# A change to a kernel

A Trainium2 kernel in Tile. Each change is traced through the code before it is run; then its result is given, and at the end why.

## The inputs

From the reference program:

~~~python
D_MODEL = 1024
BATCH = 1
SEQ = 1024
DEPTH = 1
DEC_BATCH = 8
DEC_SEQ = 1
PAST_LEN = 256
PAGE_SIZE = 128
N_HEADS = 16
HEAD_DIM = 64
KV_HEADS = 4
Q_PER_KV = N_HEADS // KV_HEADS
ATTN_SCALE = HEAD_DIM ** -0.5
IDX_HEADS = 8
IDX_DIM = 64
IDX_SCALE = IDX_DIM ** -0.5
IDX_W_SCALE = IDX_HEADS ** -0.5
TOPK_MAX = 256
QBLK = 128
D_SGU = D_MODEL
SGU_GROUPS = 8
SGU_CH = D_SGU // SGU_GROUPS
CHUNK = 128
D_FF = 4 * D_MODEL
PLE_DIM = 256
EPS = 1e-6
IN_SPLITS = (N_HEADS * HEAD_DIM, KV_HEADS * HEAD_DIM, KV_HEADS * HEAD_DIM,
             IDX_HEADS * IDX_DIM, IDX_DIM, IDX_HEADS, D_SGU, D_SGU, D_MODEL, D_MODEL)
IN_WIDTH = sum(IN_SPLITS)
kernel_name = "dsa_gmlp_gated_hybrid_step"
_first_inputs = setup_inputs
_narrow_inputs = setup_inputs
~~~

The reference program's inputs, by name, type and shape:

~~~text
x_prompt: float32 [1, 1024, 1024]
x_sample: float32 [8, 1, 1024]
cache_k: float32 [1, 20, 128, 4, 64]
cache_v: float32 [1, 20, 128, 4, 64]
cache_kidx: float32 [1, 20, 128, 64]
page_table: int32 [8, 2]
p_prompt: float32 [1, 1, 1024, 256]
p_sample: float32 [1, 8, 1, 256]
g_mix: float32 [1, 1024]
w_in: float32 [1, 1024, 6216]
g_q: float32 [1, 64]
g_k: float32 [1, 64]
g_sgu: float32 [1, 1024]
w_s: float32 [1, 8, 128, 128]
b_s: float32 [1, 8, 128]
w_o: float32 [1, 1024, 1024]
g_ffn: float32 [1, 1024]
w_up: float32 [1, 1024, 4096]
w_down: float32 [1, 4096, 1024]
g_ple: float32 [1, 1024]
w_pg: float32 [1, 1024, 1024]
w_p: float32 [1, 256, 1024]
~~~

## The kernel

This version passes the check below. Parts that the changes do not touch are left out, as marked.

~~~python
from contextlib import ExitStack
import concourse.bass as bass
import concourse.tile as tile
from concourse import mybir
from concourse._compat import with_exitstack
from concourse.masks import make_identity
F32 = mybir.dt.float32
F32R = mybir.dt.float32r
I32 = mybir.dt.int32
AF = mybir.ActivationFunctionType
ALU = mybir.AluOpType
PSUM = bass.MemoryType.PSUM
DRAM = bass.MemoryType.DRAM
P = 128
D = 1024
S = 1024
NB = 8
T = S + NB
G = T // 3
KC = D // P
NT = S // P
HQ = 16
HKV = 4
HD = 64
HI = 8
PAST = 256
NPG = 2
LD = PAST + 1
TOPK = 256
TOPK_D = 64
FFB = 8
TH = T // 2
TQ = T // 4
# ... lines 34 to 39 stand in the diff
LEAD = 3
AHEAD = {"q": -800.0, "k": -800.0, "v": -800.0, "ga": -800.0, "vb": -800.0, "u": -1500.0}
GROUP_NS = 3530.0
TAKEN = -3.2e38
FUTURE = -3.0e38
BETWEEN = -3.1e38
HIDE = -1e30
GROUPS = [(0, G), (G, 2 * G), (2 * G, 3 * G)]
LATE = [(TOPK, TOPK + (T - TOPK) // 2), (TOPK + (T - TOPK) // 2, T)]
class Counted:
    def __init__(self, eng, count):
        self._eng, self._count = eng, count
    def __getattr__(self, name):
        fn = getattr(self._eng, name)
        def call(*args, **kw):
            self._count(name, args, kw)
            return fn(*args, **kw)
        return call
@with_exitstack
def step_kernel(ctx, tc, xT, pT, w_in, w_o, w_up, w_down, w_pg, w_p, gv, gqk, wsT, b_s,
                cache_k, cache_v, cache_ki, pages, yT, kT, kiT, v_nat, vn_nat, vnsT):
    nc = tc.nc
    act, pool, sp = nc.scalar, nc.gpsimd, nc.sync
    clock = {"pe": 0.0, "dve": 0.0, "pump": False}
    def columns(ap):
        n = 1
        for d in ap.shape[1:]:
            n *= d
        return n
    def count_pe(name, args, kw):
        if name == "transpose":
            clock["pe"] += 108.0
        else:
            n = columns(args[2])
            clock["pe"] += n / 2.4 + 3.0 if args[2].dtype == F32R else max(n / 0.6, 215.0)
    def count_dve(name, args, kw):
        out = kw.get("in_values") if name == "match_replace" else kw.get("in_") if name == "max" else None
        if out is None:
            out = kw["out"] if "out" in kw else args[0]
        if not clock["pump"]:
            clock["dve"] = max(clock["dve"], clock["pe"])
        clock["dve"] += 1.05 * columns(out) + 70.0
    pe, dve = Counted(nc.tensor, count_pe), Counted(nc.vector, count_dve)
    cst = ctx.enter_context(tc.tile_pool(name="cst", bufs=1))
    big = ctx.enter_context(tc.tile_pool(name="slots", bufs=1))
    sml = ctx.enter_context(tc.tile_pool(name="small", bufs=1))
    ps = ctx.enter_context(tc.tile_pool(name="ps", bufs=1, space=PSUM))
    drm = ctx.enter_context(tc.tile_pool(name="drm", bufs=1, space=DRAM))
    ctx.enter_context(tc.manual_schedule())
    def slot(name, shape=(P, T), dt=F32):
        return big.tile(list(shape), dt, name=name, tag="s", bufs=NSLOT)
    def part(name):
        return big.tile([P, G], F32, name=name, tag="part", bufs=3)
    def wide(name, dt=F32):
        return big.tile([P, KC, T], dt, name=name, tag="wide", bufs=1)
    def small(name, shape, dt=F32, bufs=1):
        return sml.tile(list(shape), dt, name=name, tag=name, bufs=bufs)
    def bank(name):
        return ps.tile([P, 512], F32, name=name, tag="mm", bufs=4)
    def bank2(name):
        return ps.tile([P, 1024], F32, name=name, tag="big", bufs=2)
    mm = pe.matmul
    deferred = []
    background = []
    def later(n, fn):
        deferred.append([n, fn])
    def pump(ahead):
        clock["pump"] = True
        while background and clock["dve"] < clock["pe"] + GROUP_NS + ahead:
            try:
                if next(background[0]) is None:
                    break
            except StopIteration:
                background.pop(0)
        clock["pump"] = False
    paced = []
    tiny = []
    def drip():
        if tiny:
            tiny.pop(0)()
    def tick(ahead=None):
        for gen in list(paced):
            if next(gen, None) is None:
                paced.remove(gen)
        due = []
        for d in deferred:
            d[0] -= 1
            if d[0] <= 0:
                due.append(d)
        for d in due:
            deferred.remove(d)
            d[1]()
        while tiny:
            drip()
        if ahead is not None:
            pump(ahead)
    def flush():
        while deferred or tiny:
# ... lines 138 to 144 stand in the diff
    pauses = (w_in.shape[0], at_pg)
    raws, halves = {}, {}
    at = [0]
    def load_weight(n):
        if n < len(plan) and n not in raws:
            src, k, _ = plan[n]
            raws[n] = slot("wraw", [P, k, P])
            sp.dma_start(out=raws[n], in_=src)
    def split_weight(n):
        if n < len(plan) and n not in halves:
            load_weight(n)
            _, k, eng = plan[n]
            hi = slot("whi", [P, k, P], F32R)
            lo = slot("wlo", [P, k, P], F32R)
            act.copy(hi, raws[n])
            eng.tensor_tensor(out=lo, in0=raws[n], in1=hi.bitcast(F32), op=ALU.subtract)
            halves[n] = (hi, lo)
    def weight():
        n = at[0]
        at[0] += 1
        split_weight(n)
        if n + 1 not in pauses:
            split_weight(n + 1)
            if n + 2 not in pauses:
                load_weight(n + 2)
        return halves.pop(n)
    def dense(A, groups=GROUPS, W=None, base=0):
        hi, lo = W or weight()
        n = len(A[0])
        for a, b in groups:
            p = bank("acc")
            for k in range(n):
                for w, x in ((hi, A[0]), (hi, A[1]), (lo, A[0])):
                    mm(p[:, :b - a], w[:, base + k, :], x[k][:, a:b],
                       start=(k == 0 and w is hi and x is A[0]), stop=(k == n - 1 and w is lo))
            yield a, b, p[:, :b - a]
    def dense_in_step(A, jobs, hook=None, lag=0, ks=range(KC)):
        n = len(A[0])
        for step in range(n + lag * (len(jobs) - 1)):
            for j, ((hi, lo), groups, outs) in enumerate(jobs):
                at_ = step - lag * j
                if not 0 <= at_ < n:
                    continue
                k = ks[at_]
                for w, x in ((hi, A[0]), (hi, A[1]), (lo, A[0])):
                    for (a, b), p in zip(groups, outs):
                        mm(p[:, :b - a], w[:, k, :], x[k][:, a:b],
                           start=(at_ == 0 and w is hi and x is A[0]), stop=(at_ == n - 1 and w is lo))
            if hook:
                hook(step)
        return [[(a, b, p[:, :b - a]) for (a, b), p in zip(groups, outs)] for _, groups, outs in jobs]
# ... lines 196 to 200 left out
    def token_sums(sq, sel, then, make, wait):
        p = make("hst")
        for j in range(4):
            mm(p[32 * j:32 * j + 32, :QT], sel, sq[:, 2 * P * j:2 * P * j + QT], start=True, stop=True)
# ... lines 205 to 215 left out
    def inv_rms(sq, n, name, then, make=bank2, wait=later):
        r = small(name, [P, NT + 1])
        pool.memset(r, 1.0)
        def power(prompt, new):
            dve.tensor_scalar(by_pairs(r[:, :NT]), prompt[:, :, :, 0], 1.0 / n, EPS, op0=ALU.mult, op1=ALU.add)
            dve.tensor_scalar(r[:NB, NT:], new[:, 0:1], 1.0 / n, EPS, op0=ALU.mult, op1=ALU.add)
            pool.tensor_tensor(out=r, in0=r, in1=half[:, :NT + 1], op=ALU.pow)
            then(r)
        token_sums(sq, ones, power, make, wait)
# ... lines 225 to 234 left out
    def across(out, col):
        n = col.shape[0]
# ... lines 237 to 239 left out
    x0s = [slot("x0") for _ in range(KC)]
    sp.dma_start(out=raws[0][:, :FIRST], in_=w_in[0][:, :FIRST])
# ... lines 242 to 246 left out
    sp.dma_start(out=raws[0][:, FIRST:], in_=w_in[0][:, FIRST:])
# ... lines 248 to 265 left out
    for _ in range(WARM):
# ... lines 267 to 272 left out
    def square_input(k):
        if k % 2:
            act.activation(x0s[k], x0s[k], AF.Square)
# ... lines 276 to 279 left out
    for k in range(KC):
# ... lines 281 to 283 left out
        xh.append(h)
        xl.append(l)
# ... lines 286 to 294 left out
    for k in range(1, KC):
        dve.tensor_tensor(out=accsq, in0=accsq, in1=x0s[k], op=ALU.add)
# ... lines 297 to 358 left out
    def index_pages():
# ... lines 360 to 364 left out
        dve.tensor_scalar(idx, pf[:, :NB * NPG], float(P), pf[:, NB * NPG:], op0=ALU.mult, op1=ALU.add)
# ... lines 366 to 372 left out
    at[0] = 2
    qb = bank2("acc2")
    both = dense_in_step(X, [(halves.pop(0), GROUPS, [bank("acc") for _ in GROUPS]),
                             (halves.pop(1), LATE, [qb[:, :512], qb[:, 512:]])], lag=LAG)
# ... lines 377 to 381 left out
    paced.append(pages_)
# ... lines 383 to 398 left out
    def score_tiles(tiles):
        behind = None
        n = 0
        for i in tiles:
            L = (i + 1) * P
            mask[i] = m = mask_tile(i)
            for h in range(HI):
# ... lines 406 to 414 left out
                def behind(m=m, rl=rl, h=h, i=i, L=L):
                    if h == 0:
                        dve.tensor_scalar(m, rl, wi[:, i, h:h + 1], None, op0=ALU.mult)
                    else:
                        dve.scalar_tensor_tensor(out=m, in0=rl, scalar=wi[:, i, h:h + 1], in1=m,
                                                 op0=ALU.mult, op1=ALU.add)
                    if h == HI - 1:
                        pool.affine_select(out=m[:, L - P:], in_=m[:, L - P:], pattern=[[-1, P]],
                                           compare_op=ALU.is_ge, fill=FUTURE, base=0, channel_multiplier=1)
                        scored.add(i)
# ... lines 425 to 437 left out
    def take_tiles(tiles):
        while not all(i in scored for i in tiles):
            yield None
        for _ in range(TOPK // 8):
# ... lines 442 to 447 left out
        for i in tiles:
            dve.tensor_scalar(mask[i], mask[i], BETWEEN, HIDE, op0=ALU.is_gt, op1=ALU.mult)
            done.add(i)
        yield 1
    paced.append(score_tiles(range(2, NT)))
# ... lines 453 to 459 left out
    def head_scale(sq, f, then=None):
        def sums():
            pool.memset(f, 1.0)
            token_sums(sq, pair, factor, bank, later)
        def factor(prompt, new):
# ... lines 465 to 467 left out
            dve.tensor_scalar(f, f, 1.0 / HD, EPS, op0=ALU.mult, op1=ALU.add)
# ... lines 469 to 473 left out
        later(2, sums)
# ... lines 475 to 477 left out
    def square_heads(c, sq, a, b, p):
        act.activation(sq[:, a:b], p, AF.Square)
        if b == T:
            act.copy(dq[:, c, :], p[:, S - a:])
    for c in range(KC):
        qs, sq = [slot("qs", dt=F32R) for _ in range(2)], slot("sq")
        for a, b, p in dense(X):
            split_heads(qs, a, b, p, lambda: square_heads(c, sq, a, b, p))
# ... lines 486 to 488 left out
        head_scale(sq, s_q[:, c])
    dks = [None, None]
    def key_block(c, kr, sq):
# ... lines 492 to 520 left out
        head_scale(sq, f, spread)
    for c in range(HKV // 2):
        kr, sq = slot("kr"), slot("sq")
        for a, b, p in dense(X):
            act.copy(kr[:, a:b], p)
            act.activation(sq[:, a:b], p, AF.Square)
            tick(AHEAD["k"])
        key_block(c, kr, sq)
    vts = []
    vdec = small("vdec", [NB, HKV * HD])
    def value_block(c, vr):
# ... lines 532 to 535 left out
        vts.append(vt)
# ... lines 537 to 553 left out
    def decode():
        while pages_ in paced:
# ... lines 556 to 581 left out
        while len(paced) > 1 or deferred:
# ... lines 583 to 588 left out
        for b in range(NB + 1):
            if b:
                mm(lg[:NB * HI, :LD], zqi[:, b - 1].rearrange("p a c -> p (a c)"), kbs.pop(b - 1),
# ... lines 592 to 618 left out
        zqs = [slot("zq", [P, NB, NB * HQ]) for _ in range(2)]
# ... lines 620 to 643 left out
        for b in range(NB + 1):
            if b:
                kb = kbs.pop(b - 1)
# ... lines 647 to 663 left out
        dve.tensor_tensor_reduce(out=pr, in0=sd[:, :LD], in1=dm, scale=1.0, scalar=FUTURE, op0=ALU.add,
# ... lines 665 to 690 left out
        for n in range(2):
            for step in range(-1, NPG):
                for j in range(4):
                    b = 4 * n + j
                    rows = slice(b * HQ, (b + 2) * HQ)
                    if step < 0:
                        w, v = pnt[:, rows], vdec
                    else:
                        w, v = ptd[:, step * P:][:, rows], pgs[b - b % 2][:, (b % 2) * 2 + step, :]
                    mm(po[32 * j:32 * j + 32, n * PAST:(n + 1) * PAST], w, v, start=(step < 0),
                       stop=(step == NPG - 1), skip_group_check=True)
# ... lines 702 to 707 left out
        for _ in range(4):
# ... lines 709 to 719 left out
    paced.append(decode())
    project_values()
    for g in range(NT):
# ... lines 723 to 727 left out
        pool.tensor_scalar(sg, sg, 0.5, 0.5, op0=ALU.mult, op1=ALU.add)
# ... lines 729 to 731 left out
    for g in range(NT):
        vb = vba[:, g, :]
        sq = vacc if g == 0 else slot("sq")
        for a, b, p in dense(X):
            dve.tensor_tensor(out=vb[:, a:b], in0=p, in1=R[:, a:b], op=ALU.mult)
            act.activation(vb[:, a:b], vb[:, a:b], AF.Gelu_apprx_tanh)
            act.activation(sq[:, a:b], vb[:, a:b], AF.Square)
            act.activation(vb[:, a:b], vb[:, a:b], AF.Copy, scale=gvt[:, 1, g:g + 1])
            tick(AHEAD["vb"])
        if g:
            pool.tensor_tensor(out=vacc, in0=vacc, in1=sq, op=ALU.add)
# ... lines 743 to 774 left out
    def mix_out(g, vn):
# ... lines 776 to 779 left out
        dve.scalar_tensor_tensor(out=mx[:, :S].rearrange("p (n t) -> p n t", t=P),
                                 in0=p.rearrange("p (n t) -> p n t", t=P), scalar=0.5,
                                 in1=bh[:, g, :].unsqueeze(1).to_broadcast([P, NT, P]),
                                 op0=ALU.mult, op1=ALU.add)
        dve.tensor_scalar(mx[:, S:], vnd[:, g, :], w00[:, g:g + 1], bh[:, g, 0:1], op0=ALU.mult, op1=ALU.add)
# ... lines 785 to 792 left out
    def load_queries(i):
        qsts[i] = [slot("qst", [P, KC, P], F32R) for _ in range(2)]
# ... lines 795 to 804 left out
    def sgu_gate(g, groups=GROUPS, W=None):
        u, mx = us.pop(g), mixed.pop(g)
        for a, b, p in dense(X, groups, W):
# ... lines 808 to 810 left out
            dve.scalar_tensor_tensor(out=mx[:, a:b], in0=sg, scalar=1.0, in1=mx[:, a:b],
                                     op0=ALU.add, op1=ALU.mult)
# ... lines 813 to 833 left out
    while paced:
# ... lines 835 to 845 left out
    class Op:
        def __init__(self, eng, ns, fn, deps=(), prio=0.0, lag=0.0):
# ... lines 848 to 851 left out
            self.end = None
            self.on = None
            ops.append(self)
        def start(self, n, free):
            t = free[self.eng[n]]
            for d in self.deps:
                t = max(t, d.end + d.lag + (LAT if d.on != self.eng[n] else 0.0 if d.on == "PE" else LAT2))
            return t
    def emit():
        free = dict.fromkeys(engines, 0.0)
        todo = list(ops)
        while todo:
            ready = []
            for o in todo:
                if any(d.end is None for d in o.deps):
                    continue
                e, t, n = min((o.start(n, free) + o.ns[n], o.start(n, free), n) for n in range(len(o.eng)))
                ready.append((t, o.prio, len(ready), o, e, n))
            first = min(r[0] for r in ready)
            best = min((r for r in ready if r[0] <= first + SLACK), key=lambda r: (r[1], r[0]) if SLACK else r[:2])
            t, _, _, o, e, n = best
            o.end, o.on = e, o.eng[n]
# ... lines 874 to 878 left out
    for a, b in GROUPS[NG:]:
        rest = {}
        def project(eng, k, a, b, rest):
            if k == 0:
                rest["p"] = bank("acc")
# ... lines 884 to 892 left out
        def times(eng, a, b, rest):
            eng.scalar_tensor_tensor(out=mx_last[:, a:b], in0=rest["sg"], scalar=1.0, in1=mx_last[:, a:b],
                                     op0=ALU.add, op1=ALU.mult)
# ... lines 896 to 906 left out
    for tiles in pairs:
        rounds = [i for i in tiles if i not in done]
        if rounds:
            gen = takers[tiles]
            for _ in range(left(tiles)):
# ... lines 912 to 921 left out
    def unit_ops(n, i, c):
# ... lines 923 to 944 left out
        def masked(eng, h):
# ... lines 946 to 950 left out
            env["p"].append(s)
            eng.tensor_tensor_reduce(out=s, in0=env["sc", h][:, :L], in1=mask[i], scale=1.0, scalar=FUTURE,
                                     op0=ALU.add, op1=ALU.max, accum_out=env["mx"][:, h:h + 1])
# ... lines 954 to 962 left out
        some = 2 if L <= 512 else 1
        for h0 in range(0, 4, some):
# ... lines 965 to 968 left out
            s_ops.append(so)
            for h in hs:
                mo = Op("DVE", 1.06 * L + 60, lambda e, h=h: masked(e, h), [so, back3, taken.get(i)], prio)
                bo = Op("DVE", 75.0, lambda e, h=h: bias(e, h), [mo], prio)
                exps.append(Op("ACT", 1.06 * L + 240, lambda e, h=h: exponential(e, h), [bo], prio))
            s_used.append(mo)
# ... lines 975 to 1007 left out
        for j in range(i + 1):
            to = Op("PE", 430.0, lambda e, j=j: turn(e, j),
                    exps + [t_ops[-1] if t_ops else None, t_used[-2] if len(t_used) >= 2 else None], prio + T_LAST)
            t_ops.append(to)
            ko = Op(("ACT", "DVE"), (500.0, 620.0), lambda e, j=j: keep(e, j),
                    [to, pv_ops[-3] if len(pv_ops) >= 3 else None], prio - 0.5)
            t_used.append(ko)
            pv_ops.append(Op("PE", 460.0, lambda e, j=j: values(e, j),
                             [ko, gt, pv_ops[-1] if pv_ops else None], prio))
        lasts.append(t_ops[-1])
        def merge(eng):
            eng.tensor_tensor(out=env["g2"], in0=env["po"][:, :256].rearrange("p (a t) -> p a t", a=2),
                              in1=env["g2"], op=ALU.mult)
        def add(eng):
            eng.tensor_tensor(out=m[:, 2 * c:2 * c + 2, cols], in0=env["g2"], in1=env["ms"], op=ALU.add)
        mg = Op("DVE", 340.0, merge, [pv_ops[-1]], prio - 0.5)
        ends.append(Op("Pool", 700.0, add, [mg], prio))
    for n, (i, c) in enumerate(units):
        if i not in q_ops:
            query_ops(i, [lasts[n - 4]] if n >= 4 else [], n - 8.0)
        unit_ops(n, i, c)
    def new_rows(eng):
        ga, ms = small("gad", [P, KC, NB]), small("msd", [P, KC, NB])
        sp.dma_start(out=ga, in_=sga_d[:, :, S:])
        sp.dma_start(out=ms, in_=msgu_d[:, :, S:])
        eng.tensor_tensor(out=od, in0=od, in1=ga, op=ALU.mult)
        eng.tensor_tensor(out=m[:, :, S:], in0=od, in1=ms, op=ALU.add)
    new = Op("Pool", 500.0, new_rows, [lasts[2], gated_out], 2.0)
    Op("SP", 60.0, lambda e: load_weight(at[0]), [lasts[-8]], 0.0)
    mh, ml = [None] * KC, [None] * KC
    def m_hi(eng, k):
        mh[k] = slot("mh", dt=F32R)
        eng.copy(mh[k], m[:, k, :])
    def m_lo(eng, k):
        ml[k] = slot("ml", dt=F32R)
        eng.tensor_tensor(out=ml[k], in0=m[:, k, :], in1=mh[k].bitcast(F32), op=ALU.subtract)
    sw = Op("ACT", 950.0, lambda e: split_weight(at[0]), [lasts[-5]], len(units) - 5.0, lag=1000.0)
    for k in range(KC):
        done_ = [e for e, (i, c) in zip(ends, units) if c == k // 2] + [new]
        hi = Op("ACT", 960.0, lambda e, k=k: m_hi(e, k), done_ + [sw], len(units) - 4.0 + k // 2 + 1.5)
        Op("DVE", 1150.0, lambda e, k=k: m_lo(e, k), [hi], len(units) - 4.0 + k // 2 + 1.5)
    emit()
    x1_d = drm.tile([P, KC, T], F32, name="x1_d")
    W0 = weight()
    x1a = wide("x1")
    x1 = [x1a[:, k, :] for k in range(KC)]
    for k in range(KC):
        sp.dma_start(out=x1[k], in_=xT[k])
    def in_step(A, hook=None, W=None, ks=range(KC)):
        return dense_in_step(A, [(W or weight(), GROUPS, [bank("acc") for _ in GROUPS])], hook, ks=ks)[0]
    class Norm:
        def __init__(self, gi, name, x):
            self.gi, self.name, self.x = gi, name, x
# ... lines 1061 to 1074 stand in the diff
        def keep(self, r):
            self.r = r
        def hook(self, k):
            if k == 3:
                inv_rms(self.acc, D, "r_" + self.name, self.keep, wait=lambda n, fn: setattr(self, "turn", fn))
            if k == 4:
                self.turn()
            if k == KC - 1:
                self.R = along_tokens(self.r, "R_" + self.name)
    def by_halves(ap):
        return ap.rearrange("p (s c) -> p s c", s=2)
    class Pair:
        def __init__(self, name, one):
            self.one = one
            if one:
                t = bank2(name)
                self.at = [t[:, 512 * s:512 * s + TQ] for s in range(2)]
                self.all = by_halves(t)[:, :, :TQ]
            else:
                self.at = [bank(name)[:, :TQ] for _ in range(2)]
        def views(self, *aps):
            if self.one:
                return [(self.all, *map(by_halves, aps))]
            return [(self.at[s], *(ap[:, TQ * s:TQ * s + TQ] for ap in aps)) for s in range(2)]
        def to(self, out, first):
            for p, o in self.views(out):
                if first:
                    act.copy(o, p)
                else:
                    dve.tensor_tensor(out=o, in0=p, in1=o, op=ALU.add)
        def plus(self, out, other):
            for p, o, x in self.views(out, other):
                dve.tensor_tensor(out=o, in0=p, in1=x, op=ALU.add)
    xop = {}
    xg = {}
    def scale(k):
        if k == KC - 1:
            xg[k] = slot("xg")
        else:
            xg[k] = x1[k]
        act.activation(xg[k], x1[k], AF.Copy, scale=gvt[:, 2, k:k + 1])
    def quarter(kk, r, c):
        return xg[kk + 4 * r][:, c * TH:c * TH + TH]
    def less(out, x, y):
        dve.tensor_tensor(out=out, in0=x, in1=y, op=ALU.subtract)
    def x_pieces(which):
        for i, kk in which:
            x_sum(i, kk)
        for i, kk in which:
            xop[i, kk] = op = slot("xop", [P, 2, TH], F32R)
            act.copy(op[:, 0], quarter(kk, *AT[i]))
        for i, kk in which:
            less(xop[i, kk][:, 1], quarter(kk, *AT[i]), xop[i, kk][:, 0].bitcast(F32))
    AT = ((0, 0), (0, 0), (1, 0), (1, 1), (0, 1), (1, 1), (1, 0))
    def x_sum(i, kk):
        b11, b12, b21, b22 = (quarter(kk, r, c) if i > 1 or not r else None for r in range(2) for c in range(2))
        if i == 1:
            less(b11, b12, b11)
        elif i == 4:
            less(b12, b22, b12)
        elif i == 5:
            less(b22, b22, b11)
        elif i == 6:
            less(b21, b21, b22)
    wraws, wsum, wop = {}, {}, {}
    USTEPS = [(f, j) for f in range(FFB) for j in range(2)]
    def up_load(n):
        if n < len(USTEPS):
            f, j = USTEPS[n]
            wraws[n] = [slot("uraw", [P, KC, P]) for _ in range(2)]
            for r in range(2):
                sp.dma_start(out=wraws[n][r], in_=w_up[4 * f + j + 2 * r])
    def up_sums(n, last=False):
        if n < len(USTEPS):
            top, low = wraws[n]
            a11, a12, a21, a22 = top[:, :4], top[:, 4:], low[:, :4], low[:, 4:]
            if last:
                pool.tensor_tensor(out=wsum[n][:, :4], in0=a12, in1=wsum[n][:, 4:], op=ALU.subtract)
                return
            wsum[n] = w = slot("us", [P, KC, P])
            pool.tensor_tensor(out=w[:, :4], in0=a21, in1=a22, op=ALU.add)
            pool.tensor_tensor(out=w[:, 4:], in0=w[:, :4], in1=a11, op=ALU.subtract)
            pool.tensor_tensor(out=a21, in0=a11, in1=a21, op=ALU.subtract)
    def up_split(g):
        n, i = divmod(g, 7)
        if n < len(USTEPS):
            top, low = wraws[n]
            s_ = wsum[n]
            src = (top[:, :4], s_[:, :4], top[:, 4:], s_[:, :4], low[:, :4], s_[:, 4:], low[:, 4:])[i]
            wop[g] = op = slot("uop", [P, 2, 4, P], F32R)
            act.copy(op[:, 0], src)
            dve.tensor_tensor(out=op[:, 1], in0=src, in1=op[:, 0].bitcast(F32), op=ALU.subtract)
            if i == 1:
                up_sums(n, True)
    M = (mh, ml)
# ... lines 1170 to 1179 stand in the diff
        for a, b, p in blocks:
            dve.tensor_tensor(out=x1[k][:, a:b], in0=p, in1=x1[k][:, a:b], op=ALU.add)
            for _ in range(2):
                if xq and k > 1:
                    x_pieces([xq.pop(0)])
        sp.dma_start(out=x1_d[:, k, :], in_=x1[k])
# ... lines 1186 to 1191 stand in the diff
            if k - 1 < 4:
                xq += [(0, k - 1), (1, k - 1)]
# ... lines 1194 to 1204 stand in the diff
    h_d = drm.tile([FFB - 1, 4, 2, P, 2, TH], F32, name="h_d")
    hs_d = drm.tile([FFB - 1, 3, P, 2, TH], F32, name="hs_d")
    e_d = drm.tile([P, KC, T], F32, name="e_d")
    hw = x1a
    own_ops = {}
    pieces = []
    def operands(f, j, top, low):
        b11, b12 = top[:, :TH], top[:, TH:]
        b21, b22 = low[:, :TH], low[:, TH:]
        def keep(i, src):
            def piece():
                if f != DOWN[0] and i > 3:
                    sp.dma_start(out=hs_d[f, i - 4, :, j, :], in_=src)
                    return
                op = slot("hop", [P, 2, TH], F32R)
                act.copy(op[:, 0], src)
                less(op[:, 1], src, op[:, 0].bitcast(F32))
                if f == DOWN[0]:
                    own_ops[i, j] = op
                else:
                    sp.dma_start(out=h_d[f, i, :, :, j, :].rearrange("h p t -> p h t"), in_=op.bitcast(F32))
            return piece
        def sub(out, x, y):
            return lambda: less(out, x, y)
        return [keep(0, b11), sub(b11, b12, b11), keep(1, b11), keep(2, b21), keep(3, b22), sub(b12, b22, b12),
                keep(4, b12), sub(b22, b22, b11), keep(5, b22), sub(b21, b21, b22), keep(6, b21)]
    loaded = {}
    def embed_load(g):
        if g not in loaded:
            loaded[g] = [slot("pe") for _ in range(2)], slot("pwraw", [P, 4, 2, P])
            es, raw = loaded[g]
            for k in range(2):
                sp.dma_start(out=es[k], in_=pT[k])
            sp.dma_start(out=raw, in_=w_p[4 * g:4 * g + 4].rearrange("c p k m -> p c k m"))
        return loaded[g]
    def embed(g):
        es, raw = embed_load(g)
        ph, pl = [], []
        for e in es:
            ph.append(slot("ph", dt=F32R))
            act.copy(ph[-1], e)
        hi = slot("pwhi", [P, 4, 2, P], F32R)
        act.copy(hi, raw)
        def low(k):
            l = slot("pl", dt=F32R)
            pl.append(l)
            dve.tensor_tensor(out=l, in0=es[k], in1=ph[k].bitcast(F32), op=ALU.subtract)
        lo = slot("pwlo", [P, 4, 2, P], F32R)
        lows = [lambda: low(0), lambda: low(1),
                lambda: dve.tensor_tensor(out=lo, in0=raw, in1=hi.bitcast(F32), op=ALU.subtract)]
        def project(n):
            e = slot("e")
            for a, b, p in dense((ph, pl), W=(hi[:, n], lo[:, n])):
                act.activation(e[:, a:b], p, AF.Copy, scale=0.5)
                yield
            sp.dma_start(out=e_d[:, 4 * g + n, :], in_=e)
        return lows, [project(n) for n in range(4)]
    steps = [(f, o) for f in DOWN for o in range(4)]
    draw, dhalf, ds = {}, {}, {}
    def down_load(n):
        if n < len(steps):
            f, o = steps[n]
            draw[n] = slot("draw", [P, 4, 2, P])
            sp.dma_start(out=draw[n], in_=w_down[f, o])
    def down_sums(n):
        if n < len(steps):
            w = draw[n]
            a11, a12, a22, a21 = (w[:, q] for q in range(4))
            ds[n] = s_ = slot("ds", [P, 4, 2, P])
            pool.tensor_tensor(out=s_[:, 0], in0=a21, in1=a22, op=ALU.add)
            pool.tensor_tensor(out=s_[:, 1], in0=s_[:, 0], in1=a11, op=ALU.subtract)
            pool.tensor_tensor(out=s_[:, 2], in0=a11, in1=a21, op=ALU.subtract)
            pool.tensor_tensor(out=s_[:, 3], in0=a12, in1=s_[:, 1], op=ALU.subtract)
    def down_hi(n, part_):
        if n < len(steps):
            src = ds[n] if part_ else draw[n][:, :3]
            k = 4 if part_ else 3
            hi = slot("dhi", [P, k, 2, P], F32R)
            act.copy(hi, src)
            dhalf[n, part_] = [hi, None]
    def down_lo(n, part_):
        if n < len(steps):
            src = ds.pop(n) if part_ else draw[n][:, :3]
            k = 4 if part_ else 3
            hi = dhalf[n, part_][0]
            lo = slot("dlo", [P, k, 2, P], F32R)
            dve.tensor_tensor(out=lo, in0=src, in1=hi.bitcast(F32), op=ALU.subtract)
            dhalf[n, part_][1] = lo
    def along_banks(r, name):
        R = slot(name)
        for h in range(2):
            p = bank("rb")
            for t in range(4):
                c = 4 * h + t
                pe.transpose(p[:, t * P:(t + 1) * P], r[:, c:c + 1].to_broadcast([P, P]), ident)
            act.copy(R[:, 512 * h:512 * h + 512], p)
        q = bank("rbd")
        pe.transpose(q[:, :NB], r[:NB, NT:NT + 1].to_broadcast([NB, P]), ident[:NB, :NB])
        act.copy(R[:, S:], q[:, :NB])
        return R
    def up_product(n, i, pair, start, between=None):
        w = wop.pop(7 * n + i)
        for kk in range(4):
            if between and kk == 2:
                between()
            x = xop[i, kk]
            for l, r in ((0, 0), (0, 1), (1, 0)):
# ... lines 1312 to 1319 stand in the diff
        c11, c12, c21, c22 = top[:, :TH], top[:, TH:], low[:, :TH], low[:, TH:]
        u = slot("u0", [P, TH]) if n == 0 else hw[:, 2, TH * (n % 2):TH * (n % 2) + TH]
        end = n == len(USTEPS) - 1
        tiles = {}
        def close_top():
            dve.scalar_tensor_tensor(out=c12, in0=c12, scalar=0.0, in1=n1.R[:, TH:], op0=ALU.max, op1=ALU.mult)
            act.activation(top, top, AF.Square)
# ... lines 1327 to 1333 stand in the diff
                x_pieces(FIRST_X[i])
            if i:
# ... lines 1336 to 1350 stand in the diff
            if n == 0 and i == 2:
                between = lambda: n1.turn()
            if n == 0 and i == 6:
                def between():
                    n1.R = along_banks(n1.r, "R_1")
            name = "adadcbc"[i]
            if i in (0, 1, 4, 5):
                tiles[name] = Pair("p" + name, name in "ad")
            t = tiles[name]
            up_product(n, i, t, i in (0, 1, 4, 5), between)
            if n == 0 and i == 1:
                inv_rms(n1.acc, D, "r_1", n1.keep, make=bank, wait=lambda _, fn: setattr(n1, "turn", fn))
            if i == 0:
                t.to(u, True)
                if squared:
                    x = squared.pop()
                    act.activation(x, x, AF.Square)
            elif i == 1:
                t.to(c22, True)
            if i == (6 if n == 0 else 3):
                for p, o, r in tiles["a"].views(c11, n1.R[:, :TH]):
                    dve.scalar_tensor_tensor(out=o, in0=p, scalar=0.0, in1=r, op0=ALU.max, op1=ALU.mult)
            if i == 4:
                t.to(c22, False)
            elif i == 5:
                t.to(u, False)
                tiles["d"].plus(c12, u)
                if n:
                    close_top()
                dve.tensor_tensor(out=c22, in0=c22, in1=u, op=ALU.add)
            elif i == 6:
                t.plus(c21, u)
                if n == 0:
                    close_top()
                dve.scalar_tensor_tensor(out=low, in0=low, scalar=0.0, in1=n1.R, op0=ALU.max, op1=ALU.mult)
                if end:
                    act.activation(low, low, AF.Square)
                else:
                    squared.append(low)
        while pieces and not end:
            pieces.pop(0)()
        pieces += operands(f, j, top, low)
    ops = {DOWN[0]: own_ops}
    late = {}
    def split_op(f, i):
        if (f, i) in late:
            raw = late.pop((f, i))
            hl = [slot("hop", [P, 2, TH], F32R) for _ in range(2)]
            act.copy(hl[0], raw)
            less(hl[1], raw, hl[0].bitcast(F32))
            for j in range(2):
                ops[f][i, j] = (hl[0][:, j], hl[1][:, j])
    def load_op(f, i):
        if f is None:
            return
        if i > 3:
            late[f, i] = raw = slot("hraw", [P, 2, TH])
            sp.dma_start(out=raw, in_=hs_d[f, i - 4])
            return
        hl = [slot("hop", [P, 2, TH], F32R) for _ in range(2)]
        for h in range(2):
            sp.dma_start(out=hl[h].bitcast(F32), in_=h_d[f, i, h])
        d = ops.setdefault(f, {})
        for j in range(2):
            d[i, j] = (hl[0][:, j], hl[1][:, j])
    def right(f, i, j):
        op = ops[f][i, j]
        return op if isinstance(op, tuple) else (op[:, 0], op[:, 1])
    def product(n, f, i, w, pair, start):
        hi, lo = dhalf[n, w[0]]
        hi, lo = hi[:, w[1]], lo[:, w[1]]
        for j in range(2):
            xh, xl = right(f, i, j)
            for l, x in ((hi, xh), (hi, xl), (lo, xh)):
                for s in range(2):
                    mm(pair.at[s], l[:, j, :], x[:, TQ * s:TQ * s + TQ],
                       start=(start and j == 0 and l is hi and x is xh),
# ... lines 1428 to 1441 stand in the diff
    for n, (f, o) in enumerate(steps):
        down_load(n + 2)
        first, last = f == DOWN[0], f == DOWN[-1]
        follows = None if last else DOWN[DOWN.index(f) + 1]
        c11, d12 = acc[:, 2 * o, :TH], acc[:, 2 * o, TH:]
        c21, c22 = acc[:, 2 * o + 1, :TH], acc[:, 2 * o + 1, TH:]
        u2 = u2s[o // 2][:, o % 2]
        if o == 1:
            for i in range(2):
                load_op(follows, i)
        if o:
            load_op(follows, o + 3)
        if last and o == 0:
            n2 = Norm(3, "2", [acc[:, 2 * (k % 4) + k // 4, :] for k in range(KC)])
        add_x1 = n - X1_AT if 0 <= n - X1_AT < KC else None
        if add_x1 is not None:
            xr = slot("xr")
            r = 2 * ((o + 2) % 4) + add_x1 // 4
            sp.dma_start(out=xr, in_=x1_d[:, r // 2 + 4 * (r % 2), :])
        def free(i):
            if o == 3 and i in (2, 3):
                load_op(follows, i)
        end = n == len(steps) - 1
        if end:
            lows, last_embed = embed(1)
            load_weight(at_pg)
            load_weight(at_pg + 1)
# ... lines 1469 to 1476 stand in the diff
        if end:
            lows.pop(0)()
        down_sums(n + 1)
        down_hi(n + 1, 0)
        product(n, f, 2, A12, a, False)
        a.to(c11, first)
        free(2)
        if o > 1:
            split_op(follows, o + 2)
        product(n, f, 3, S4, d, False)
        d.to(d12, first)
        free(3)
        if end:
            lows.pop(0)()
        down_lo(n + 1, 0)
        down_hi(n + 1, 1)
        split_op(f, 6)
        c = Pair("pc", False)
        product(n, f, 4, S3, c, True)
        c.to(c22, False)
        free(4)
        b = Pair("pb", False)
# ... lines 1499 to 1504 stand in the diff
        product(n, f, 6, A22, c, False)
        c.to(c21, first)
        free(6)
        dhalf.pop((n, 0))
        dhalf.pop((n, 1))
        draw.pop(n)
        if add_x1 is not None:
            pool.tensor_tensor(out=acc[:, r, :], in0=acc[:, r, :], in1=xr, op=ALU.add)
        if o == 3:
            ops.pop(f)
        if last:
            def close(o=o, d12=d12, u2=u2):
                dve.tensor_tensor(out=d12, in0=d12, in1=u2, op=ALU.add)
# ... lines 1518 to 1527 stand in the diff
    for block in last_embed:
        for _ in block:
            if splits:
                splits.pop(0)()
    X2 = (n2.hi, n2.lo)
    x2 = n2.x
    for k in range(KC):
        e = slot("e")
        sp.dma_start(out=e, in_=e_d[:, k, :])
        z = slot("y")
        for a, b, p in (dense(X2) if k else in_step(X2, n2.hook, ks=ks)):
            dve.tensor_tensor(out=z[:, a:b], in0=p, in1=n2.R[:, a:b], op=ALU.mult)
            act.activation(z[:, a:b], z[:, a:b], AF.Tanh, scale=0.5)
            dve.scalar_tensor_tensor(out=z[:, a:b], in0=z[:, a:b], scalar=1.0, in1=e[:, a:b],
                                     op0=ALU.add, op1=ALU.mult)
            eng = dve if k == KC - 1 else pool
            eng.tensor_tensor(out=z[:, a:b], in0=z[:, a:b], in1=x2[k][:, a:b], op=ALU.add)
            if k == KC - 1:
                sp.dma_start(out=yT[k][:, a:b], in_=z[:, a:b])
        if k < KC - 1:
            sp.dma_start(out=yT[k], in_=z)
def kernel(x_prompt, x_sample, cache_k, cache_v, cache_kidx, page_table, p_prompt, p_sample, g_mix, w_in,
           g_q, g_k, g_sgu, w_s, b_s, w_o, g_ffn, w_up, w_down, g_ple, w_pg, w_p):
    import numpy as np
    import concourse.bacc as bacc
    from concourse.bass_utils import run_bass_kernel_spmd
    def lay(a):
        return np.ascontiguousarray(np.asarray(a))
    def chunks(w):
        k, m = w.shape
        return lay(w.reshape(k // P, P, m // P, P).transpose(2, 1, 0, 3))
    def feature_major(a, b):
        a = np.concatenate([np.asarray(a).reshape(S, -1), np.asarray(b).reshape(NB, -1)], 0)
        return lay(a.T.reshape(-1, P, T))
    wi_ = np.asarray(w_in)[0]
    edges = np.cumsum([0, 1024, 256, 256, 512, 64, 8, 1024, 1024, 1024, 1024])
    wq, wk, wv, wqi, wki, wwi, wu, wvb, wga, wgb = [wi_[:, a:b] for a, b in zip(edges[:-1], edges[1:])]
    first = np.concatenate([wki, wwi, np.zeros((D, P - HD - HI), wi_.dtype)], 1)
    ugb = [wu[:, :P]]
    for g in range(NT):
        ugb += [wu[:, (g + 1) * P:(g + 2) * P]] * (g + 1 < NT) + [wgb[:, g * P:(g + 1) * P]]
    w_in_t = chunks(np.concatenate([first, wqi, wq, wk, wv, wga, wvb] + ugb, 1))
    wd = np.asarray(w_down)[0].reshape(FFB, 2, 2, P, 2, 4, P).transpose(0, 5, 3, 4, 1, 2, 6)
    wd = np.stack([wd[:, :, :, a, b] for a, b in ((0, 0), (0, 1), (1, 1), (1, 0))], 3)
    gvec = np.stack([np.asarray(g)[0].reshape(KC, P) for g in (g_mix, g_sgu, g_ffn, g_ple)], 0)
    ins = {
        "xT": feature_major(x_prompt, x_sample),
        "pT": feature_major(p_prompt, p_sample),
        "w_in": w_in_t,
# ... lines 1577 to 1595 left out
    args = {n: nc.dram_tensor(n, a.shape, mybir.dt.from_np(a.dtype), kind="ExternalInput").ap()
# ... lines 1597 to 1612 left out
~~~

## The check

Each version is built for the chip and then run in the instruction-level simulator with its race detector on. The run must end, and the outputs must be finite and agree with the reference within bounds. A version can fail by a data race, a semaphore race, a deadlock, NaN or inf, wrong values, a read of memory that it has not written, or a refusal by the build. The simulator fills memory that was never written with NaN and refuses most reads of bytes that still belong to an earlier tile. Tile gives a tile its slot at its first write; tiles of one tag take their slots in the order in which the code first writes them, while other ready work may be reordered; a deadlock over slots is found when the kernel is built.

## Change 1, to the kernel above

~~~diff
--- before.py
+++ after.py
@@ -34,6 +34,7 @@
 DOWN = [FFB - 1] + list(range(FFB - 1))
 X1_AT = 12
 EPS = 1e-6
+QKV = range(5, 17)
 NG, FILL = 2, 3.0
 LAT, LAT2, SLACK, S_FIRST, T_LAST = 180.0, 60.0, 0.0, 1.5, 0.1
 NSLOT = 40
@@ -138,7 +139,7 @@
             while tiny:
                 drip()
             tick()
-    plan = [(w_in[c], KC, pool if c > 1 else dve) for c in range(w_in.shape[0])]
+    plan = [(w_in[c], KC, dve if c < 2 or c in QKV else pool) for c in range(w_in.shape[0])]
     plan += [(w_o[c], KC, dve) for c in range(KC)]
     at_pg = len(plan)
     plan += [(w_pg[c], KC, dve) for c in range(KC)]
@@ -1061,14 +1062,19 @@
             self.hi, self.lo = [None] * KC, [None] * KC
             self.acc = slot("acc")
             self.n = 0
-        def square(self, k):
+            self.sums = []
+        def square(self, k, eng=None):
             self.n += 1
             if self.n == 1:
                 act.activation(self.acc, self.x[k], AF.Square)
-            else:
-                sq = slot("sq")
-                act.activation(sq, self.x[k], AF.Square)
-                dve.tensor_tensor(out=self.acc, in0=self.acc, in1=sq, op=ALU.add)
+                return
+            sq = slot("sq")
+            act.activation(sq, self.x[k], AF.Square)
+            eng = eng or (dve if self.n == KC else pool)
+            self.sums.append(lambda: eng.tensor_tensor(out=self.acc, in0=self.acc, in1=sq, op=ALU.add))
+        def add_squares(self):
+            while self.sums:
+                self.sums.pop(0)()
         def split(self, k):
             self.hi[k], self.lo[k] = slot("nh", dt=F32R), slot("nl", dt=F32R)
             split_scaled(self.x[k], self.hi[k], self.lo[k], gvt[:, self.gi, k:k + 1])
@@ -1170,10 +1176,10 @@
     n1 = Norm(2, "1", x1)
     xq = []
     for k in range(KC):
-        if k == 4:
-            up_load(0)
-        if k == 6:
-            up_sums(0)
+        if k in (3, 4):
+            up_load(k - 3)
+        if k in (5, 6):
+            up_sums(k - 5)
         blocks = in_step(M, W=W0 if k == 0 else None) if k in (0, KC - 1) else dense(M)
         while xq and k == KC - 1:
             x_pieces([xq.pop(0)])
@@ -1186,6 +1192,7 @@
         if k == KC - 1:
             scale(k)
         n1.square(k)
+        n1.add_squares()
         if k:
             if k < KC - 1:
                 scale(k - 1)
@@ -1194,11 +1201,10 @@
             elif k - 1 == 4:
                 xq += [(i, 0) for i in range(2, 7)]
             elif k - 1 == 5:
-                xq += [(2, 1), (3, 1)]
+                xq += [(i, 1) for i in range(2, 7)]
         if k == KC - 2:
             for g in range(LEAD):
                 up_split(g)
-            up_load(1)
             scale(k)
             xq += [(2, 2), (3, 2)]
     X1 = (n1.hi, n1.lo)
@@ -1312,8 +1318,7 @@
                 for s_ in range(2):
                     mm(pair.at[s_], w[:, l, kk, :], x[:, r, TQ * s_:TQ * s_ + TQ],
                        start=(start and kk == 0 and l + r == 0), stop=(kk == 3 and l == 1), skip_group_check=not start)
-    FIRST_X = {1: [(2, 3), (3, 3)], 2: [(4, 1), (4, 2)], 3: [(4, 3), (5, 1)],
-               4: [(5, 2), (5, 3), (6, 1)], 5: [(6, 2), (6, 3)]}
+    FIRST_X = {1: [(2, 3), (3, 3)], 2: [(4, 2), (4, 3)], 3: [(5, 2)], 4: [(5, 3), (6, 2)], 5: [(6, 3)]}
     squared = []
     for n, (f, j) in enumerate(USTEPS):
         top, low = (hw[:, 0, :], hw[:, 4, :]) if n % 2 == 0 else (hw[:, 1, :], hw[:, 5, :])
@@ -1327,7 +1332,7 @@
         for i in range(7):
             if i == 0 and n:
                 up_load(n + 1)
-            if i == 4:
+            if i == 4 and n:
                 up_sums(n + 1)
             up_split(7 * n + i + LEAD)
             if n == 0 and i in FIRST_X:
@@ -1336,15 +1341,15 @@
                 for _ in range(2):
                     if pieces:
                         pieces.pop(0)()
-            if end and i == 0:
+            if end and i == 2:
                 embed_load(0)
-            if end and i == 1:
-                lows, first_embed = embed(0)
-            if end and 0 < i < 4:
-                lows.pop(0)()
             if end and i == 3:
                 down_load(0)
                 down_load(1)
+            if end and i == 4:
+                lows, first_embed = embed(0)
+            if end and i > 3:
+                lows.pop(0)()
             if end and i == 6:
                 down_sums(0)
             between = None
@@ -1428,14 +1433,13 @@
                        stop=(j == 1 and l is lo), skip_group_check=not start)
     A11, A12, A22 = (0, 0), (0, 1), (0, 2)
     S1, S2, S3, S4 = (1, 0), (1, 1), (1, 2), (1, 3)
-    for at_, step in zip((7, 8, 11, 12), [lambda i=i, part_=part_: i(0, part_) for part_ in range(2)
-                                          for i in (down_hi, down_lo)]):
+    for at_, step in zip((3, 4, 9, 10), [lambda i=i, part_=part_: i(0, part_) for part_ in range(2)
+                                         for i in (down_hi, down_lo)]):
         pieces.insert(at_, step)
     for block in first_embed:
         for _ in block:
-            for _ in range(2):
-                if pieces:
-                    pieces.pop(0)()
+            if pieces:
+                pieces.pop(0)()
     acc = wide("acc")
     u2s = [slot("u2", [P, 2, TH]) for _ in range(2)]
     n2 = None
@@ -1469,8 +1473,12 @@
         a = Pair("pa", True)
         product(n, f, 0, A11, a, True)
         a.to(u2, first)
+        if pieces:
+            pieces.pop(0)()
         d = Pair("pd", True)
         product(n, f, 1, S1, d, True)
+        while pieces:
+            pieces.pop(0)()
         d.to(c22, first)
         if last and o:
             close()
@@ -1499,6 +1507,8 @@
         product(n, f, 5, S2, b, True)
         b.to(u2, False)
         free(5)
+        if last:
+            n2.add_squares()
         if end:
             lows.pop(0)()
         down_lo(n + 1, 1)
@@ -1518,10 +1528,11 @@
                 both = acc[:, 2 * o + 1, :].rearrange("p (s c) -> p s c", s=2)
                 dve.tensor_tensor(out=both, in0=both, in1=u2.unsqueeze(1).to_broadcast([P, 2, TH]), op=ALU.add)
                 for k in (o, o + 4):
-                    n2.square(k)
+                    n2.square(k, dve)
             if o == 2:
                 embed_load(1)
     close()
+    n2.add_squares()
     ks = [0, 4, 1, 5, 2, 6, 3, 7]
     splits = [lambda k=k: n2.split(k) for k in ks]
     splits.insert(1, lambda: split_weight(at_pg))
~~~

### Trace

1. Hunks in order.
   - `QKV = range(5, 17)` is new.
   - `plan` sends the `lo` subtraction of weights 5..16 to `dve` instead of `pool`.
   - `Norm.square` gains `eng`, queues its add in `self.sums`, and `add_squares` runs the queue (tag "s").
   - The w_o loop moves `up_load(0/1)` to k=3/4 and `up_sums(0/1)` to k=5/6, adds `n1.add_squares()`, and queues (2..6, 1).
   - `FIRST_X` is shortened, and `up_sums(n + 1)` needs `n`.
   - At the last up step, `embed_load` moves to i=2, `embed` to i=4, and `lows` to i=4,5,6.
   - The down-weight splits are inserted at (3,4,9,10), with one piece per embed block and the remaining pieces inside down step 0.
   - `n2.add_squares()` is called in the last pass and after the final `close()`; `close` passes `dve`.

2. Plan. The columns are 1 block (first), 4 of wqi, then 8 q, 2 k and 2 v, so 5..16 is exactly q, k, v. The instruction is `eng.tensor_tensor(out=lo, in0=raws[n], in1=hi.bitcast(F32))`, the form `dve` already ran for c<2: two SBUF inputs over all 128 partitions, start quadrants equal. `Counted` finds `out` in kw. The DVE clock grows, so `pump` traces background rounds later. `take_tiles` still yields until its tiles are in `scored`, and leftover rounds are run by the `takers`/`left(tiles)` loop, parts of which are left out.

3. Norm. The queued lambda closes over the local `sq` and `eng`, which are fresh per call. For n1, `square(k)` is followed at once by `add_squares()`. The first call writes `acc` directly; calls 2..7 add on Pool and call 8 (`self.n == KC`) on DVE. All touch a tracked tile in SBUF, so Pool is legal and the Pool-to-DVE change is ordered by Tile. Could `scale(k-1)` change x1 before its square is taken? The Square of k-1 reads it one trip earlier, so no.

4. x pieces by trip. k=1..4 each queue (0,k-1),(1,k-1), popped at k=2..5: 8. k=5 queues (2..6,0), popped at k=6: 13. k=6 queues (2..6,1) after `scale(5)`, so xg[5] is ready; then (2,2),(3,2) after `scale(6)`. k=7 pops 7: 20. `FIRST_X` lists (2,3),(3,3),(4,2),(4,3),(5,2),(5,3),(6,2),(6,3): 8, total 28, each once. The in-place sums need i ascending per kk: kk=1 goes 2,3,4,5,6; kk=2 goes 2,3, then 4 at i=2, 5 at i=3, 6 at i=4; kk=3 goes 2,3,4,5,6. Product 4 needs (4,*) by i=4 and has it at i=2; product 5 has (5,3) at i=4; product 6 has (6,3) at i=5. No operand is missing.

5. Up weights. wraws[1] is loaded at k=4 and summed at k=6. Step n=0 skips both calls (`i == 0 and n`, `i == 4 and n`). n=1 loads 2 at i=0 and sums it at i=4. `up_split(7)`, run at n=0, i=4, finds wraws[1] and wsum[1]. Each set is summed once, which matters because a21 is overwritten in place.

6. Slots, tag "s", limit 40. At the tail of k=6: mh/ml 16, w_o[7] halves 2, `acc` 1, xop 13, uraw 4, us 2 = 38; the square's `sq` makes 39 and then goes. The three `up_split` tiles give 39, 40, 41. Does the third `uop` close a cycle? It needs one release. PE's next work is `in_step(M)` for k=7, whose step 0 is the last reader of mh[0], ml[0]. Those matmuls need the w_o[7] halves (split in k=6's `weight()`) and three "mm" banks, freed by DVE adds traced before the splits. None needs uop[2], nor any ACT or DVE instruction behind it. The next allocations of the tag come later in code. PE runs on, mh[0] frees, ACT continues. This costs a stall and no cycle, given that other ready work may proceed while a first write waits.

7. Other slot points. k=6 blocks: after block two 16+4+1+12+4+2 = 39. n=0, i=1: xop 22, acc, xg7, u0, uraw 4, us 2, uop 4 = 35. n=0, i=5: 28 xop, uraw 2, us 1, u0, uop 4, about 36. n≥1, i=0: 28+R 1+raws 4+us 1+uop 4 = 38, plus a `hop` in transit, as many as before. Last step, i=2: xop 20, R, raws and us 3, uop 4, pe/pwraw 3, hop 3 = 34. At i=4 it is about 30. All fit.

8. Last up step. Pieces of n=14 number 11, with two pops for i=1..6 making 12, so none is left before `pieces +=`. `lows` has three entries, popped at i=4,5,6, after `embed(0)` is called at i=4; `pl` and `pwlo` are written before `first_embed` reads them. `down_sums(0)` at i=6 follows `down_load(0)` at i=3.

9. Piece order after insertion: keep0, sub, keep1, hi(0,0), lo(0,0), keep2, keep3, sub, keep4, hi(0,1), lo(0,1), sub, keep5, sub, keep6: 15. Four projections of three blocks pop 12. Down step 0 pops keep5 after `a.to(u2, first)`, then sub and keep6 after product 1. Products 0 and 1 need own_ops 0,1 and both dhalf parts, already traced; products 5 and 6 come later.

10. These late pieces read `hw`, which is `x1a`, in tag "wide" with bufs=1, while `acc = wide("acc")` wants the same memory. Is `acc` written before the last read? `a.to(u2, first)` writes a "u2" slot, not `acc`. The first `acc` write is `d.to(c22, first)`, and `while pieces: pieces.pop(0)()` stands directly above it. The last readers, keep6's ACT copy and DVE `less`, precede it and depend on nothing in `acc`, so the release is reachable.

11. n2. `close()` for o-1 queues its adds and they run after product 5 of the same step; o=0 has an empty queue and an existing n2. The final `close()` is followed by `n2.add_squares()`, before the hook's `inv_rms(self.acc, ...)` at step 3. All 8 squares enter the sum. At most two `sq` slots wait, with about 31 live.

12. Forecast. The closest points are the 41st tile at k=6, closed by k=7's `in_step(M)` releasing mh[0] without needing the waiting copy, and the late reads of `hw`, closed by `while pieces` before `d.to(c22, first)`. The remaining doubt is how strictly the builder orders a slot wait against later PE work, and the shifted background pace. The change is expected to hold.

Verdict before the run: it passes the check (chance of passing: 79 in 100).

### Result

The version passed the check. It also gave the right result on a Trainium2 chip.

## Why change 1 passed

A near version deadlocked:

~~~text
DeadlockException: Deadlock detected!
Tile acc_14317 (needed by I-14352, InstTensorCopy from kernel.py::1108) is waiting for a slot of tag 'wide' of pool 'slots' (bufs=1); all of that tag's slots are held by x1_9466.
If the tiles on a line above must be live at the same time, raise bufs= for their tag or give some of them another tag.
  line 1610, in kernel: with tile.TileContext(nc) as tc:
~~~

From that version to this one:

~~~diff
--- before.py
+++ after.py
@@ -1478,7 +1478,7 @@
         d = Pair("pd", True)
         product(n, f, 1, S1, d, True)
-        d.to(c22, first)
         while pieces:
             pieces.pop(0)()
+        d.to(c22, first)
         if last and o:
             close()
~~~

The change delays the last reads of `hw`, which is `x1a`. After insertion `pieces` holds 15 entries. The twelve blocks of `first_embed` now pop one each, so `keep(5, b22)`, the last `sub` and `keep(6, b21)` remain when `acc = wide("acc")` is called. Tag "wide" has `bufs=1`, so the first write of `acc` needs `x1a` fully released.

In down step 0, `a.to(u2, first)` writes a "u2" slot. The first write into `acc` is `d.to(c22, first)`. The lines `while pieces:` / `pieces.pop(0)()` directly above it issue every remaining read of `x1a` first. Those reads need nothing from `acc`.

The near version differs only in putting `d.to(c22, first)` above that loop. Its message fits: `acc_14317`, needed by an `InstTensorCopy`, waits for tag 'wide', held by `x1_9466`. With `first` true, `Pair.to` is `act.copy`. The copy waits for a slot whose last readers, including the `act.copy` in `keep(6, b21)`, are issued behind it. The message names the tile and the holder but not the readers. Those follow from the code. The rule comes from the message and the stated slot behaviour: a slot is taken at first write and must be free by then.

The trace in hindsight. The forecast was right. Step 10 decided it: it named `acc` against `x1a` in tag "wide" and the `while pieces` loop above `d.to(c22, first)`, exactly what the near version breaks. Step 9's counts hold on recount: 15 pieces, 12 popped, three left. Step 6's sums of 38, 39 and 41 also hold. 

Step 2 rested partly on left-out lines about the `takers` rounds. Step 6 assumed that a waiting first write leaves PE free to release `mh[0]`. The pass settles that this build finds no cycle there, and that the changed background pace does no harm. The run on the chip gave the right result as well.

To carry over. When reads of a tile in a `bufs=1` tag are deferred past the `tile()` call of its successor, count the deferred pieces left and find the successor's first write. Under `tc.manual_schedule()`, every remaining read that is on that write's engine, or that waits for the write or for work behind it, must be issued above that write.
